# A change to a kernel

A Trainium2 kernel in raw Bass. Each change is traced through the code before it is run; then its result is given, and at the end why.

## The inputs

From the reference program:

~~~python
D_MODEL = 1024
BATCH = 1
SEQ = 256
DEPTH = 2
N_MIXERS = 4
N_PER_MIXER = tuple((DEPTH - m + N_MIXERS - 1) // N_MIXERS for m in range(N_MIXERS))
PLE_DIM = 256
ROPE_THETA = 10000.0
EPS = 1e-6
Q_BLOCK = 128
D_FF = (-((-8 * D_MODEL) // 3) + 255) // 256 * 256
GLA_HEADS = 4
GLA_DK = D_MODEL // 2
GLA_DV = D_MODEL
GLA_HK = GLA_DK // GLA_HEADS
GLA_HV = GLA_DV // GLA_HEADS
GLA_RANK = 16
GLA_TAU = 16.0
GLA_CHUNK = 64
GLA_IN = 2 * GLA_DK + 2 * GLA_DV + 2 * GLA_RANK
DIFF_HEAD_DIM = 64
DIFF_HEADS = D_MODEL // (2 * DIFF_HEAD_DIM)
DIFF_IN = 3 * D_MODEL
SSD_D_INNER = 2 * D_MODEL
SSD_HEAD_DIM = 64
SSD_HEADS = SSD_D_INNER // SSD_HEAD_DIM
SSD_GROUPS = 8
SSD_STATE = 128
SSD_CONV = 5
SSD_CHUNK = 128
SSD_CONV_DIM = SSD_D_INNER + 2 * SSD_GROUPS * SSD_STATE
SSD_IN = SSD_D_INNER + SSD_CONV_DIM + 2 * SSD_HEADS
DIL_PAIRS = ((128, 1), (512, 4), (2048, 16))
DIL_GROUPS = len(DIL_PAIRS)
DIL_HEADS = 16
DIL_HEAD_DIM = 64
DIL_WIDTH = DIL_HEADS * DIL_HEAD_DIM
def setup_inputs(seed=0):
    out = dict(first_inputs(seed))
    for name, value in second_inputs(seed + 1).items():
        if name != "x":
            out[name + "_2"] = value
    return out
def setup_inputs(seed=0):
    import zlib
    import numpy as np
    out = dict(_drawn_inputs(seed))
    spreads = {}
    factors = {'ple_norm': 4.369,
     'gla_b_gate_f': 8.0,
     'gla_b_gate_b': 8.0,
     'diff_lam_q1': 4.683,
     'diff_lam_k1': 6.922,
     'diff_lam_q2': 3.745,
     'diff_lam_k2': 6.36,
     'norm_g_2': 4.069,
     'q_norm_g_2': 8.0,
     'k_norm_g_2': 8.0}
    for name, (base, spread) in spreads.items():
        noise = np.random.default_rng([zlib.crc32(name.encode()), seed]).standard_normal(out[name].shape)
        drawn = base * np.exp(spread * noise) if base else spread * noise
        out[name] = jnp.asarray(drawn.astype(out[name].dtype))
    for name, factor in factors.items():
        out[name] = (out[name] * factor).astype(out[name].dtype)
    return out
~~~

## The kernel

This version passes the check below. Parts that the changes do not touch are left out, as marked.

~~~python
import math
from contextlib import ExitStack
import numpy as np
import concourse.bass as bass
from concourse import mybir
from concourse.alu_op_type import AluOpType as ALU
F32 = mybir.dt.float32
F32R = mybir.dt.float32r
U32 = mybir.dt.uint32
ACT = mybir.ActivationFunctionType
AXX = mybir.AxisListType.X
P = 128
SEQ, D = 256, 1024
TT = SEQ // P
KT = D // P
NW = 512
EPS = 1e-6
FF = (-((-8 * D) // 3) + 255) // 256 * 256
FKT = FF // P
FT = FF // 256
PLE = 256
HALF = D // 2
GLA_H, GLA_HK, GLA_HV, GLA_C, GLA_R = 4, 128, 256, 64, 16
GLA_K = GLA_H * GLA_HK
DF_H, DF_HD = 8, 64
LAMBDA_INIT = 0.8 - 0.6 * math.exp(-0.3)
MB_H, MB_HD = 16, 64
CONV_K = 3
IN, OUT = KT // 2, [KT // 4] * 4
LAYER = [IN] * FT + [FKT // 2] * 2 + [IN, 1] * 2
TILES = [1] + [IN] * 6 + [IN] * 2 + LAYER
GLA_IN, GLA_OUT, FFN_IN0 = 0, 7, 9
# ... lines 33 to 41 stand in the diff
TILES += [IN] * 8 + [IN] * 2
CV_OUT = CV_IN + 8
MB_IN = CV_OUT + 2
TILES += [IN] * 8 + OUT
MB_OUT = MB_IN + 8
END = [0]
for _n in TILES:
# ... lines 49 to 51 left out
AHEAD = 6
def plan(first, tiles, steps):
    base = END[first]
    found = [(base + u, 1, n, step, arg) for u, row in steps.items() for n, (step, arg) in enumerate(row)]
# ... lines 56 to 67 stand in the diff
    _steps.setdefault(_u, []).append(_step)
MB_PLAN = plan(MB_IN, 8, _steps)
MB_QK = (0, 1, 3, 4)
C_NORM, C_GLA, C_DF, C_QG, C_KG, C_CONV, N_COLS = 0, 64, 66, 67, 68, 69, 69 + KT * CONV_K
K_ID, K_TRI, K_MASK, K_COS, K_SIN, K_DIST, N_CONST = 0, 128, 384, 640, 768, 896, 896 + 384
R_GQ, R_GK, R_LAM, N_ROWS = 0, 128, 256, 512
T_BANKS = (4, 5, 6, 7)
class Count:
    def __init__(self, sem):
        self.sem, self.value, self.turn, self.rate = sem, {}, None, {}
    def up(self, name, by=1):
        self.value[name] = self.value.get(name, 0) + by
        return self.value[name]
    def wait(self, eng, name, value):
        if self.turn is not None:
            eng.wait_ge(self.sem(name), self.turn * self.rate[name] + value)
        elif value > 0:
            eng.wait_ge(self.sem(name), value)
    def enter(self, turn, rate):
        self.turn, self.rate, self.before = turn, rate, dict(self.value)
# ... lines 88 to 93 left out
def build(nc, stream, x, p, cols_d, rows_d, consts_d, wgate_d, out):
    ctx = ExitStack()
    with ctx:
        def sb(name, shape, dt=F32, scope=ctx):
            return scope.enter_context(nc.sbuf_tensor(name, shape, dt))
        sems = {}
        def sem(name):
            if name not in sems:
                sems[name] = ctx.enter_context(nc.semaphore(name))
            return sems[name]
        bank = [ctx.enter_context(nc.psum_tensor(f"bank{b}", [P, NW], F32)) for b in range(8)]
# ... lines 105 to 108 left out
        X = (sb("x_hi", [P, KT, SEQ], F32R), sb("x_lo", [P, KT, SEQ], F32R))
        Y = (sb("y_hi", [P, KT, SEQ], F32R), sb("y_lo", [P, KT, SEQ], F32R))
        PT = (sb("p_hi", [P, 2, SEQ], F32R), sb("p_lo", [P, 2, SEQ], F32R))
        p_tok = sb("p_tok", [P, 2, TT, PLE])
        cols = sb("cols", [P, N_COLS])
# ... lines 114 to 119 left out
        neg_half = sb("neg_half", [P, 16])
        rstd_q = sb("rstd_q", [P, TT])
        ident = consts[:, K_ID:K_ID + P]
# ... lines 123 to 127 left out
        qkT = sb("gla_qkT", [P, 2, GLA_H * SEQ], scope=s)
# ... lines 129 to 152 left out
        sig = sb("ple_gate", [P, TT, NW], scope=s)
        gated = sb("ple_gated", [P, TT, NW], scope=s)
        s.close()
# ... lines 156 to 173 stand in the diff
        cu = sb("cv_u", [P, 2, SEQ + CONV_K - 1], scope=s)
        cc = sb("cv_c", [P, 4, SEQ], scope=s)
        s.close()
        s = phase()
        mtok = sb("mb_tok", [P, 2, TT, NW], scope=s)
        msq = sb("mb_sq", [P, TT, NW], scope=s)
# ... lines 180 to 183 left out
        mss = sb("mb_ss", [P, 3, TT * 8], scope=s)
# ... lines 185 to 193 left out
        def layer(n):
            return (FFN_IN0, FFN_OUT0, PLE0) if n == 0 else (FFN_IN1, FFN_OUT1, PLE1)
        @block.sync
        def _(sp):
# ... lines 198 to 212 left out
            for half in range(2):
                sp.wait_ge(sem("h_new"), 28 + 2 * (half + 1))
                sp.dma_start(out.rearrange("(t p) d -> p t d", p=P)[:, :, half * HALF:(half + 1) * HALF],
                             h[:, :, half * HALF:(half + 1) * HALF]).then_inc(sem("out_done"), 16)
            sp.wait_ge(sem("out_done"), 32)
# ... lines 218 to 232 stand in the diff
                    .then_inc(sem("pool_step"), 1)
                c.wait(pool, "pool_step", c.up("pool_step"))
                power(ms[:, j, 0, :], ms[:, j, 1, :], rstd[:, j, :], TT, 1.0 / D).then_inc(sem("rstd"), 1)
            nc.gpsimd.memset(neg_half[:, :], -0.5).then_inc(sem("pool_step"), 1)
            c.wait(pool, "pool_step", c.up("pool_step"))
            row_norm(0)
            pool.wait_ge(sem("rstd"), 1)
            nc.gpsimd.tensor_scalar(rstd_q[:, :], rstd[:, 0, :], GLA_HK ** -0.5, None, ALU.mult)\
                .then_inc(sem("rstd_q"), 1)
            pool.wait_ge(sem("gla_sq"), TT * GLA_H)
# ... lines 243 to 255 stand in the diff
                pool.wait_ge(sem("mb_ss"), TT * (t + 1))
                power(mss[:, 0, :], mss[:, 1, :], mss[:, 2, :], TT * 8, 1.0 / MB_HD).then_inc(sem("mb_rstd"), 1)
        @block.scalar
        def _(act):
            c = Count(sem)
            pos = [0]
            A = nc.scalar.activation
            def split_to(end):
                for u in range(pos[0], min(end, UNITS)):
                    c.wait(act, f"raw{u % RAW}", 16 * (u // RAW + 1))
                    if u >= RING:
                        c.wait(act, "w_used", u - RING + 1)
                    w = 256 if u == 0 else 2 * NW
                    A(whi[:, u % RING, 0:w], raw[:, u % RAW, 0:w], ACT.Copy).then_inc(sem("w_hi"), 1)
                pos[0] = max(pos[0], min(end, UNITS))
            def lhs_hi(dst, gain, banks):
                for b in banks:
                    c.wait(act, "lhs_filled", c.up("lhs_filled"))
                    kt = 2 * (b - T_BANKS[0])
                    for k in range(2):
                        scale = 1.0 if gain is None else gain(kt + k)
                        last = A(dst[0][:, kt + k, :], bank[b][:, k * SEQ:(k + 1) * SEQ], ACT.Copy, scale=scale)
# ... lines 278 to 283 stand in the diff
                for t in range(TT):
                    c.wait(act, "stats", c.value.get("stats", 0))
                    A(junk[:, :], h[:, t, half * HALF:(half + 1) * HALF], ACT.Square,
                      accum_out=stats[:, j, half, t:t + 1]).then_inc(sem("stats"), 1)
                    c.up("stats")
            def next_lhs(j, dst, tile):
# ... lines 290 to 296 left out
            def evacuate(tile, j, dst, width, signal, func=ACT.Copy, scale=None):
                split_to(END[tile + 1] + AHEAD)
                act.wait_ge(sem("rstd"), j + 1)
                c.wait(act, "w_used", END[tile + 1])
                for t in range(TT):
                    A(dst(t), bank[2 * (tile % 2) + t][:, 0:width], func,
                      scale=(scale if scale is not None else rstd[:, j, :])[:, t:t + 1]).then_inc(sem(signal), 1)
# ... lines 304 to 339 left out
            for g in range(4):
                act.wait_ge(sem("gla_head"), 2 * (g // 2) + 2)
                for k in range(2):
                    c.wait(act, "gla_sq", c.value.get("gla_sq", 0))
                    hd = 2 * (g // 2) + k
                    A(junk[:, 0:GLA_HV], bank[2 * (g % 2) + g // 2][:, k * GLA_HV:(k + 1) * GLA_HV], ACT.Square,
                      accum_out=oss[:, 0, (g % 2) * GLA_H + hd:(g % 2) * GLA_H + hd + 1]).then_inc(sem("gla_sq"), 1)
                    c.up("gla_sq")
            lhs_hi(Y, lambda kt: cols[:, C_GLA + kt % 2:C_GLA + kt % 2 + 1], T_BANKS)
# ... lines 349 to 355 stand in the diff
                    for k in range(TT):
                        A(sg[:, (t - tin) % 2, k, :], bank[2 * (t % 2) + k][:, 0:256], ACT.Silu,
                          scale=rstd[:, j, k:k + 1]).then_inc(sem("ffn_silu"), 1)
# ... lines 359 to 383 left out
                for half in range(2):
# ... lines 385 to 392 left out
                    if half == 0:
                        split_to(END[t + 2] + 2 + AHEAD)
                        lhs_hi(Y if src is X else X, norm_gain(j + 1), (4, 5))
                        squares(j + 1, 0)
                split_to(END[tple + 4] + 1 + AHEAD)
# ... lines 398 to 458 stand in the diff
                c.wait(act, "w_used", END[t + 1])
                for k in range(TT):
                    A(cact[:, (t - CV_IN) % 2, k, 0, :], bank[2 * (t % 2) + k][:, 2 * P:3 * P], ACT.Copy,
                      scale=rstd[:, 6, k:k + 1])
                    A(cact[:, (t - CV_IN) % 2, k, 1, :], bank[2 * (t % 2) + k][:, 3 * P:4 * P], ACT.Silu,
                      scale=rstd[:, 6, k:k + 1]).then_inc(sem("cv_act"), 1)
# ... lines 465 to 483 left out
                        act.wait_ge(sem("mb_ss"), TT * m)
                    act.wait_ge(sem("mb_in"), TT * (t + 1))
                    for k in range(TT):
                        A(msq[:, k, :], mtok[:, m % 2, k, :], ACT.Square).then_inc(sem("mb_sq"), 1)
# ... lines 488 to 526 left out
        def _(dve):
# ... lines 528 to 530 left out
            def split_to(end):
                for u in range(pos[0], min(end, UNITS)):
                    c.wait(dve, "w_hi", u + 1)
                    w = 256 if u == 0 else 2 * NW
                    V.tensor_tensor(wlo[:, u % RING, 0:w], raw[:, u % RAW, 0:w],
                                    whi[:, u % RING, 0:w].bitcast(F32), ALU.subtract).then_inc(sem("w_lo"), 1)
                pos[0] = max(pos[0], min(end, UNITS))
# ... lines 538 to 544 left out
                            .then_inc(sem("lhs"), 1)
# ... lines 546 to 550 left out
                    last.then_inc(sem("lhs"), 1)
            def norm_gain(j):
                return lambda kt: cols[:, C_NORM + j * KT + kt:C_NORM + j * KT + kt + 1]
            def residual(tile, half):
                split_to(END[tile + 1] + AHEAD - 2)
                c.wait(dve, "w_used", END[tile + 1])
                for t in range(TT):
                    V.tensor_tensor(h[:, t, half * HALF:(half + 1) * HALF], h[:, t, half * HALF:(half + 1) * HALF],
                                    bank[2 * (tile % 2) + t][:, :], ALU.add).then_inc(sem("h_new"), 1)
            def mixer_out(tile, j, dst):
                residual(tile, 0)
                split_to(END[tile + 1] + 2 + AHEAD)
# ... lines 563 to 568 stand in the diff
            V.memset(zT[32:33, :], 1.0).then_inc(sem("gla_ones"), 1)
            split_to(END[2] + AHEAD)
            dve.wait_ge(sem("gla_zT_filled"), 1)
            V.tensor_copy(zT[0:32, :], bank[4][0:32, 0:SEQ]).then_inc(sem("gla_zT"), 1)
            split_to(END[3] + AHEAD)
            for g in range(4):
                dve.wait_ge(sem("gla_ln"), g + 1)
                V.scalar_tensor_tensor(la[:, g % 2, (g // 2) * GLA_K:(g // 2 + 1) * GLA_K], bank[T_BANKS[g]][:, :],
                                       0.0, gtmp[:, g, :], ALU.min, ALU.subtract).then_inc(sem("gla_la"), 1)
# ... lines 578 to 641 left out
                def product(t):
                    split_to(END[t + 1] + AHEAD)
                    for k in range(TT):
                        c.wait(dve, "ffn_silu", c.up("ffn_silu"))
                        V.scalar_tensor_tensor(mid[:, (t - tin) % 2, k, :], bank[2 * (t % 2) + k][:, 256:512],
                                               rstd[:, j, k:k + 1], sg[:, (t - tin) % 2, k, :],
                                               ALU.mult, ALU.mult).then_inc(sem("ffn_mid"), 1)
# ... lines 649 to 692 left out
                                        gated[:, k, :], ALU.add).then_inc(sem("h_new"), 1)
# ... lines 694 to 700 left out
            for w in range(2):
                for m in range(2):
# ... lines 703 to 707 left out
                    V.tensor_tensor(rot[:, w, 1, :, lo + HD2:hi], sin[:, :, HD2:DF_HD],
                                    g[:, 0:HD2].unsqueeze(1).to_broadcast([P, TT, HD2]), ALU.mult)\
                        .then_inc(sem("df_rot"), 1)
            lrow = rows[:, R_LAM:R_LAM + 4 * DF_HD].rearrange("p (a b e) -> p a b e", a=2, b=2)
            V.tensor_tensor(do[:, 0, 0:2 * DF_HD].rearrange("p (a e) -> p a e", a=2),
                            lrow[:, :, 0, :], lrow[:, :, 1, :], ALU.mult).then_inc(sem("df_lam"), 1)
# ... lines 714 to 720 stand in the diff
                                    AXX, ALU.add).then_inc(sem(sig_ss), 1)
            def head_unit(t, tok, ss, sig_rstd, signal):
                dve.wait_ge(sem(sig_rstd), t + 1)
                for k in range(TT):
# ... lines 725 to 743 stand in the diff
                                                   sn[:, m, u, :].unsqueeze(1).to_broadcast([P, 4, HD2]), ALU.mult)
                    last.then_inc(sem("df_swap"), 1)
                    dve.wait_ge(sem("df_swap"), TT * t + k + 1)
# ... lines 747 to 806 stand in the diff
                split_to(END[t + 1] + AHEAD)
                for k in range(TT):
                    c.wait(dve, "cv_act", c.up("cv_act"))
                    for m in range(2):
                        src = bank[2 * (t % 2) + k][:, (1 - m) * P:(2 - m) * P]
# ... lines 812 to 821 left out
                def step(ins):
                    ins.then_inc(sem("cv_step"), 1)
                    c.wait(dve, "cv_step", c.up("cv_step"))
# ... lines 825 to 878 left out
            def mb_y(g):
                dve.wait_ge(sem("mb_o"), 2 * (g + 1))
                dve.wait_ge(sem("mb_in"), TT * (7 + g))
                V.tensor_tensor(mz[:, :, g * NW:(g + 1) * NW], mz[:, :, g * NW:(g + 1) * NW],
                                mo[:, :, g * NW:(g + 1) * NW], ALU.mult).then_inc(sem("mb_y"), 1)
# ... lines 884 to 890 stand in the diff
                    mb_max(arg)
                elif step == "av" and arg % 4 == 3:
# ... lines 893 to 901 left out
        def _(pe):
# ... lines 903 to 905 left out
            def claim(b):
                if b in free:
                    c.wait(pe, *free[b])
            def product(tile, lhs, signal, kt0=0, need=None, hooks=(), width=NW, by=1, beside=None, part=None):
                pair = 2 * (tile % 2)
                hooks = dict(hooks)
                n = TILES[tile]
                for k in range(n):
                    if beside is not None:
                        beside(END[tile] + k)
                    if k in hooks:
                        hooks[k]()
# ... lines 918 to 925 stand in the diff
                    for t in range(TT):
                        for kk in range(each):
                            kt = kt0 + 2 * k + kk
# ... lines 929 to 938 left out
            def lhs_T(src, banks):
                need = []
                for b in banks:
                    claim(b)
                    for k in range(2):
                        for t in range(TT):
                            kt = 2 * (b - T_BANKS[0]) + k
# ... lines 946 to 949 left out
                    need.append(free[b])
                return need
# ... lines 952 to 962 stand in the diff
                product(tile + 1, lhs, signal, hooks=[(2, lambda: got.extend(h_T(0, version)))])
                return got
            pe.wait_ge(sem("consts_in"), 16)
            pe.wait_ge(sem("x_in"), 16)
            need = lhs_T(h, T_BANKS)
# ... lines 968 to 1137 left out
                c.up("h_new", 4)
                return half1
            half = ffn(0, X, got)
# ... lines 1141 to 1205 stand in the diff
                claim(b)
                for m in range(2):
                    for tt in range(TT):
# ... lines 1209 to 1292 left out
def _units(w, tiles):
    k = w.shape[0]
    return np.concatenate([w[:, t].reshape(k // 256, 2, P, NW).transpose(0, 2, 1, 3).reshape(k // 256, P, 2 * NW)
                           for t in tiles])
def _plain(n):
    return [slice(t, t + NW) for t in range(0, n, NW)]
def _ordered(width, *tiles):
    return [slice(t * width, (t + 1) * width) for t in tiles]
def _parts(w):
    return np.concatenate([_units(w[k:k + HALF], _plain(D)) for k in (0, HALF)])
# ... lines 1303 to 1309 left out
    up = same & (i[:, None] <= i[None, :])
    down = same & (i[:, None] >= i[None, :])
    strict = same & (i[:, None] > i[None, :])
    half = DF_HD // 2
# ... lines 1314 to 1322 left out
def kernel(**inputs):
# ... lines 1324 to 1330 left out
    def layer(n):
        gate, proj = _units(a["ple_w_gate"][n], _plain(D)), _units(a["ple_w_proj"][n], _plain(D))
        return [_units(a["ffn_w_in"][n], _grouped(2 * FF, 2, 256)), _units(a["ffn_w_out"][n], _plain(D)),
# ... lines 1334 to 1340 stand in the diff
             a["ple_norm"][1], a["norm_g_2"][0], a["norm_g_2"][1]]
    cols = np.concatenate(
        [g.reshape(-1, P).T for g in norms + [a["gla_g_out"][0], a["diff_g_sub"][0]]]
# ... lines 1344 to 1360 left out
~~~

## The check

Each version is built for the chip and then run in the instruction-level simulator with its race detector on. The run must end, and the outputs must be finite and agree with the reference within bounds. A version can fail by a data race, a semaphore race, a deadlock, NaN or inf, wrong values, a read of memory that it has not written, or a refusal by the build. The simulator fills memory that was never written with NaN and refuses most reads of bytes that still belong to an earlier tile. The race detector takes semaphore waits and drains, with what follows from them, as order. Queue order serves between TensorE's matmuls and transposes, except in the row-tile case below; on another engine it does not order a compute instruction's write after an earlier compute instruction's read, whatever the distance. It also counts as data races, when nothing orders them, two engines on one PSUM bank and 32-partition quadrant, reads included; two matmuls from different row tiles of one tiling mode into one bank and quadrant; and two Pool instructions in which different Q7 cores both read or both write the same 16 partitions, the cores being counted from each operand's start partition. A wait on an engine's compute instruction covers its earlier compute instructions. Most reads of SBUF or PSUM bytes last written under another tensor's name are refused, padding included.

## Change 1, to the kernel above

~~~diff
--- before.py
+++ after.py
@@ -33,9 +33,9 @@
 FFN_OUT0 = FFN_IN0 + FT
 PLE0 = FFN_OUT0 + 2
 DF_IN = PLE0 + 4
-TILES += [IN] * 6 + [IN] * 2 + LAYER
+TILES += [IN] * 6 + OUT + LAYER
 DF_OUT = DF_IN + 6
-FFN_IN1 = DF_OUT + 2
+FFN_IN1 = DF_OUT + 4
 FFN_OUT1 = FFN_IN1 + FT
 PLE1 = FFN_OUT1 + 2
 CV_IN = PLE1 + 4
@@ -56,12 +56,32 @@
     found += [(END[first + t + 1], 2, 0, "tile", t) for t in range(tiles)]
     return [(u, step, arg) for u, _, _, step, arg in sorted(found, key=lambda x: x[:3])]
 _steps = {1: [("second", 0)]}
+for _n, _u in enumerate(((5, 6, 8), (8, 10, 13), (13, 15, 17))):
+    for _step, _at in zip(("sums", "rope", "qkT"), _u):
+        _steps.setdefault(_at, []).append((_step, _n))
+_steps.setdefault(21, []).extend([("av", _h) for _h in range(4)] + [("osq", 0)])
+_steps.setdefault(25, [])
+for _h in range(DF_H):
+    _u = 14 + _h if _h < 4 else 15 + _h
+    for _step, _at in (("scores", _u), ("soft", _u + 1), ("aT", _u + 2)):
+        _steps.setdefault(_at, []).append((_step, _h))
+for _u, _step in ((16, "rope"), (18, "sums"), (18, "qkT")):
+    _steps[_u].append((_step, 3))
+_steps.setdefault(22, []).append(("osums", 0))
+_steps.setdefault(23, []).append(("norm", 0))
+_steps.setdefault(24, []).append(("half", 0))
+_steps[25].extend([("av", _h) for _h in range(4, DF_H)] + [("osq", 1)])
+_steps.setdefault(26, []).append(("osums", 1))
+_steps.setdefault(27, []).append(("norm", 1))
+_steps.setdefault(28, []).append(("half", 1))
+DF_PLAN = plan(DF_IN, 6, _steps)
+_steps = {1: [("second", 0)]}
 for _h in range(MB_H):
     _u = 12 + _h if _h < 8 else 16 + _h
     _pT = _u + (3 if _h < 12 else 2)
     for _step, _at in (("scores", _u), ("exp", _u + 1), ("pT", _pT), ("av", _pT + (2 if _h < 14 else 1))):
         _steps.setdefault(_at, []).append((_step, _h))
-for _n, _u in enumerate(((4, 6, 7), (8, 10, 11), (17, 19, 20), (20, 22, 23))):
+for _n, _u in enumerate(((4, 6, 8), (8, 10, 11), (17, 19, 20), (20, 22, 23))):
     for _step, _at in zip(("sums", "unit", "qkT"), _u):
         _steps.setdefault(_at, []).append((_step, _n))
 for _u, _step in ((29, ("z", 0)), (31, ("half", 0)), (34, ("z", 1)), (35, ("half", 1))):
@@ -156,18 +176,18 @@
         s = phase()
         dtok = sb("df_tok", [P, 2, TT, NW], scope=s)
         dsq = sb("df_sq", [P, TT, NW], scope=s)
-        dm2 = sb("df_m2", [P, TT, NW], scope=s)
+        dp = sb("df_p", [P, 2, 2, TT, SEQ], scope=s)
+        daT = sb("df_aT", [P, 4, NW], scope=s)
+        dm2 = sb("df_m2", [P, NW], scope=s)
         dT = sb("df_qkT", [P, 2, DF_H, SEQ], scope=s)
         dv = sb("df_v", [P, TT, D], scope=s)
         do = sb("df_o", [P, TT, D], scope=s)
         rot = sb("df_rot", [P, 2, 2, TT, P], scope=s)
         dss = sb("df_ss", [P, 3, TT * 8], scope=s)
-        dstat = sb("df_stat", [P, 2, 16], scope=s)
+        dqr = sb("df_q_rstd", [P, 2, TT * 8], scope=s)
+        dstat = sb("df_stat", [P, DF_H, 16], scope=s)
         lam = sb("df_lam", [P, 8], scope=s)
         s.close()
-        dp = dtok[:, :, :, :].rearrange("p a t n -> p (a t n)").rearrange("p (b c q k) -> p b c q k", b=2, c=2, q=TT)
-        da = dsq[:, :, :].rearrange("p b (q k) -> p b q k", q=TT)
-        daT = dm2
         s = phase()
         cact = sb("cv_act", [P, 2, TT, 2, P], scope=s)
         cprod = sb("cv_prod", [P, 2, TT, 2, P], scope=s)
@@ -218,15 +238,12 @@
         @block.gpsimd
         def _(pool):
             c = Count(sem)
-            def power(src, mean, dst, n, scale, gain=None):
-                nc.gpsimd.tensor_scalar(mean, src, scale, EPS, ALU.mult, ALU.add).then_inc(sem("pool_step"), 1)
+            def step(ins):
+                ins.then_inc(sem("pool_step"), 1)
                 c.wait(pool, "pool_step", c.up("pool_step"))
-                last = nc.gpsimd.tensor_tensor(dst, mean, neg_half[:, 0:n], ALU.pow)
-                if gain is not None:
-                    last.then_inc(sem("pool_step"), 1)
-                    c.wait(pool, "pool_step", c.up("pool_step"))
-                    last = nc.gpsimd.tensor_scalar(dst, dst, gain, None, ALU.mult)
-                return last
+            def power(src, mean, dst, n, scale, eps=EPS):
+                step(nc.gpsimd.tensor_scalar(mean, src, scale, eps, ALU.mult, ALU.add))
+                return nc.gpsimd.tensor_tensor(dst, mean, neg_half[:, 0:n], ALU.pow)
             def row_norm(j):
                 pool.wait_ge(sem("stats"), 4 * (j + 1))
                 nc.gpsimd.tensor_tensor(ms[:, j, 0, :], stats[:, j, 0, :], stats[:, j, 1, :], ALU.add)\
@@ -243,13 +260,25 @@
             power(oss[:, 0, :], oss[:, 1, :], oss[:, 2, :], TT * GLA_H, 1.0 / GLA_HV).then_inc(sem("gla_rstd"), 1)
             for j in (1, 2, 3):
                 row_norm(j)
-            for t in range(4):
-                pool.wait_ge(sem("df_ss"), TT * (t + 1))
-                power(dss[:, 0, :], dss[:, 1, :], dss[:, 2, :], TT * 8, 1.0 / DF_HD).then_inc(sem("df_rstd"), 1)
+            for m in range(4):
+                pool.wait_ge(sem("df_ss"), TT * (m + 1))
+                dst, by = (dqr[:, m // 3, :], DF_HD ** 0.5) if m in (0, 3) else (dss[:, 2, :], 1.0)
+                power(dss[:, 0, :], dss[:, 1, :], dst, TT * 8, by * by / DF_HD, by * by * EPS)\
+                    .then_inc(sem("df_rstd"), 1)
             for g in range(2):
+                r0 = dstat[:, 4 * g:4 * g + 4, 12:14].rearrange("p a q -> p q a")
+                view = [dss[:, n, 0:8].rearrange("p (q a) -> p q a", q=TT) for n in range(3)]
+                pool.wait_ge(sem("df_recip"), 2 * 4 * (g + 1))
+                if g == 0:
+                    pool.wait_ge(sem("df_rstd"), 4)
+                else:
+                    pool.wait_ge(sem("df_y"), 1)
+                step(nc.gpsimd.tensor_tensor(view[1], r0, r0, ALU.mult))
                 pool.wait_ge(sem("df_oss"), TT * (g + 1))
-                power(dss[:, 0, 0:8], dss[:, 1, 0:8], dss[:, 2, 0:8], 8, 1.0 / (2 * DF_HD), 1.0 - LAMBDA_INIT)\
-                    .then_inc(sem("df_orstd"), 1)
+                step(nc.gpsimd.tensor_tensor(view[0], view[0], view[1], ALU.mult))
+                by = 1.0 / (1.0 - LAMBDA_INIT)
+                step(power(dss[:, 0, 0:8], dss[:, 1, 0:8], dss[:, 2, 0:8], 8, by * by / (2 * DF_HD), by * by * EPS))
+                nc.gpsimd.tensor_tensor(view[2], view[2], r0, ALU.mult).then_inc(sem("df_orstd"), 1)
             for j in (4, 5, 6, 7):
                 row_norm(j)
             for t in range(4):
@@ -278,6 +307,13 @@
                     last.then_inc(sem("lhs_hi"), 1)
             def norm_gain(j):
                 return lambda kt: cols[:, C_NORM + j * KT + kt:C_NORM + j * KT + kt + 1]
+            def mixer_lhs(j, dst, out):
+                split_to(END[out + 4] - 1 + AHEAD + 1)
+                lhs_hi(dst, norm_gain(j), (4, 5))
+                squares(j, 0)
+                split_to(END[out + 4] + 1 + AHEAD)
+                lhs_hi(dst, norm_gain(j), (6, 7))
+                squares(j, 1)
             def squares(j, half):
                 if j:
                     act.wait_ge(sem("h_new"), 4 * (j - 1) + 2 * (half + 1))
@@ -349,7 +385,10 @@
             def ffn(n, src):
                 tin, tout, tple = layer(n)
                 j = 3 * n + 1
-                next_lhs(j, src, tin - 2)
+                if n == 0:
+                    next_lhs(j, src, tin - 2)
+                else:
+                    mixer_lhs(j, src, tin - 4)
                 def tile(t):
                     split_to(END[t + 1] + AHEAD)
                     c.wait(act, "w_used", END[t + 1])
@@ -398,61 +437,68 @@
                 lhs_hi(Y if src is X else X, norm_gain(j + 1), (6, 7))
                 squares(j + 1, 1)
             ffn(0, X)
-            for t in range(6):
-                dst = (lambda k, t=t: dtok[:, t % 2, k, :]) if t < 4 else \
-                    (lambda k, t=t: dv[:, k, (t - 4) * NW:(t - 3) * NW])
-                split_to(END[DF_IN + t] + 1 + AHEAD)
-                if 2 <= t < 4:
+            def df_tile(t):
+                if t >= 4:
+                    evacuate(DF_IN + t, 3, lambda k: dv[:, k, (t - 4) * NW:(t - 3) * NW], NW, "df_in")
+                    return
+                if t >= 2:
                     act.wait_ge(sem("df_T_filled"), 2 * (t - 1))
-                if t >= 2:
-                    for b in range(2):
-                        g = 2 * (t - 2) + b
-                        act.wait_ge(sem("df_T_filled"), g + 1)
-                        hd = 4 * ((t - 2) % 2) + 2 * b
-                        A(dT[:, (t - 2) // 2, hd:hd + 2, :],
-                          bank[T_BANKS[g % 4]][:, :].rearrange("p (a s) -> p a s", a=2), ACT.Copy)\
-                            .then_inc(sem("df_T"), 1)
-                evacuate(DF_IN + t, 3, dst, NW, "df_in")
-                if t < 4:
-                    if t:
-                        act.wait_ge(sem("df_ss"), TT * t)
-                    act.wait_ge(sem("df_in"), TT * (t + 1))
-                    for k in range(TT):
-                        A(dsq[:, k, :], dtok[:, t % 2, k, :], ACT.Square).then_inc(sem("df_sq"), 1)
+                evacuate(DF_IN + t, 3, lambda k: dtok[:, t % 2, k, :], NW, "df_in")
+                if t:
+                    act.wait_ge(sem("df_ss"), TT * t)
+                act.wait_ge(sem("df_in"), TT * (t + 1))
+                for k in range(TT):
+                    A(dsq[:, k, :], dtok[:, t % 2, k, :], ACT.Square).then_inc(sem("df_sq"), 1)
+            def df_qkT(t):
+                for b in range(2):
+                    act.wait_ge(sem("df_T_filled"), 2 * t + b + 1)
+                    hd = 4 * (t // 2) + 2 * b
+                    A(dT[:, (0, 1, 1, 0)[t], hd:hd + 2, :], bank[6 + b][:, :].rearrange("p (a s) -> p a s", a=2),
+                      ACT.Copy).then_inc(sem("df_T"), 1)
             def df_exp(hd):
-                act.wait_ge(sem("df_max"), 3 * (hd + 1))
                 if hd >= 2:
-                    act.wait_ge(sem("df_a"), 2 * (hd - 1))
+                    act.wait_ge(sem("df_aT_filled"), hd - 1)
                 for m in range(2):
+                    act.wait_ge(sem("df_max"), 4 * hd + 2 * (m + 1))
                     for q in range(TT):
-                        A(dp[:, hd % 2, m, q, :], bank[T_BANKS[2 * (hd % 2) + m]][:, q * SEQ:(q + 1) * SEQ], ACT.Exp,
-                          scale=DF_HD ** -0.5, bias=dstat[:, hd % 2, 4 + 2 * m + q:5 + 2 * m + q],
-                          accum_out=dstat[:, hd % 2, 8 + 2 * m + q:9 + 2 * m + q]).then_inc(sem("df_exp"), 1)
+                        col = q * 8 + 2 * (hd % 4) + m
+                        A(dp[:, hd % 2, m, q, :], bank[4 + m][:, q * SEQ:(q + 1) * SEQ], ACT.Exp,
+                          scale=dqr[:, hd // 4, col:col + 1], bias=dstat[:, hd, 4 + 2 * m + q:5 + 2 * m + q],
+                          accum_out=dstat[:, hd, 8 + 2 * m + q:9 + 2 * m + q]).then_inc(sem("df_exp"), 1)
             def df_copy(hd):
                 act.wait_ge(sem("df_aT_filled"), hd + 1)
-                if hd >= 2:
-                    act.wait_ge(sem("df_av"), hd - 1)
-                A(daT[:, hd % 2, :], bank[hd % 2][:, :], ACT.Copy).then_inc(sem("df_aT"), 1)
-            act.wait_ge(sem("df_lam"), 2)
-            A(lam[:, 2:4], lam[:, 0:2], ACT.Exp).then_inc(sem("df_lamexp"), 1)
-            df_exp(0)
-            for hd in range(DF_H):
-                if hd + 1 < DF_H:
-                    df_exp(hd + 1)
-                df_copy(hd)
-                if hd % 4 == 3:
-                    act.wait_ge(sem("df_av"), hd + 1)
-                    g = hd // 4
-                    for q in range(TT):
-                        A(do[:, q, g * NW:(g + 1) * NW], bank[2 + q][:, :], ACT.Copy).then_inc(sem("df_o"), 1)
-            for g in range(2):
-                act.wait_ge(sem("df_a"), 2 * DF_H)
-                act.wait_ge(sem("df_o"), TT * (g + 1))
+                if hd >= 4:
+                    act.wait_ge(sem("df_av"), hd - 3)
+                A(daT[:, hd % 4, :], bank[6][:, :], ACT.Copy).then_inc(sem("df_aT"), 1)
+            def df_out(hd):
+                act.wait_ge(sem("df_av"), hd + 1)
+                A(do[:, :, (hd - 1) * P:(hd + 1) * P], bank[7 - hd // 2 % 2][:, :].rearrange("p (q n) -> p q n", q=TT),
+                  ACT.Copy).then_inc(sem("df_o"), 1)
+            def df_osq(g):
+                act.wait_ge(sem("df_ss"), TT * 4)
+                act.wait_ge(sem("df_o"), 2 * (g + 1))
                 if g:
                     act.wait_ge(sem("df_oss"), TT * g)
                 for q in range(TT):
                     A(dsq[:, q, :], do[:, q, g * NW:(g + 1) * NW], ACT.Square).then_inc(sem("df_osq"), 1)
-            lhs_hi(X, lambda kt: cols[:, C_DF:C_DF + 1], T_BANKS)
+            act.wait_ge(sem("df_lam"), 2)
+            A(lam[:, 2:4], lam[:, 0:2], ACT.Exp).then_inc(sem("df_lamexp"), 1)
+            for u, step, arg in DF_PLAN:
+                split_to(u + AHEAD + 1)
+                if step == "tile":
+                    df_tile(arg)
+                elif step == "qkT":
+                    df_qkT(arg)
+                elif step == "scores":
+                    df_exp(arg)
+                elif step == "aT":
+                    df_copy(arg)
+                elif step == "av" and arg % 2 == 1:
+                    df_out(arg)
+                elif step == "osq":
+                    df_osq(arg)
+                elif step == "half":
+                    lhs_hi(X, lambda kt: cols[:, C_DF:C_DF + 1], (4, 5) if arg == 0 else (6, 7))
             ffn(1, Y)
             def conv_tile(t):
                 split_to(END[t + 1] + AHEAD)
@@ -563,6 +609,13 @@
                 lhs_lo(dst, norm_gain(j), (4, 5))
                 residual(tile + 1, 1)
                 split_to(END[tile + 2] + 1 + AHEAD)
+                lhs_lo(dst, norm_gain(j), (6, 7))
+            def parts_out(out, j, dst):
+                residual(out + 2, 0)
+                split_to(END[out + 4] - 1 + AHEAD)
+                lhs_lo(dst, norm_gain(j), (4, 5))
+                residual(out + 3, 1)
+                split_to(END[out + 4] + 1 + AHEAD)
                 lhs_lo(dst, norm_gain(j), (6, 7))
             dve.wait_ge(sem("cols_in"), 16)
             lhs_lo(X, norm_gain(0), T_BANKS)
@@ -714,7 +767,9 @@
             dve.wait_ge(sem("df_lam"), 1)
             V.tensor_reduce(lam[:, 0:2], do[:, 0, 0:2 * DF_HD].rearrange("p (a e) -> p a e", a=2), AXX, ALU.add)\
                 .then_inc(sem("df_lam"), 1)
-            def head_sums(t, sq, ss, sig_sq, sig_ss):
+            def head_sums(t, sq, ss, sig_sq, sig_ss, sig_rstd):
+                if t:
+                    dve.wait_ge(sem(sig_rstd), t)
                 dve.wait_ge(sem(sig_sq), TT * (t + 1))
                 for k in range(TT):
                     V.tensor_reduce(ss[:, 0, k * 8:(k + 1) * 8], sq[:, k, :].rearrange("p (a e) -> p a e", a=8),
@@ -725,19 +780,19 @@
                     x3 = tok[:, t % 2, k, :].rearrange("p (a e) -> p a e", a=8)
                     V.tensor_tensor(x3, x3, ss[:, 2, k * 8:(k + 1) * 8].unsqueeze(2).to_broadcast([P, 8, NW // 8]),
                                     ALU.mult).then_inc(sem(signal), 1)
-            dve.wait_ge(sem("df_rot"), 4)
-            for t in range(4):
-                split_to(END[DF_IN + t + 1] + AHEAD)
-                head_sums(t, dsq, dss, "df_sq", "df_ss")
-                split_to(END[DF_IN + t + 1] + AHEAD + 1)
-                head_unit(t, dtok, dss, "df_rstd", "df_unit")
-                w = t // 2
+            def df_rope(t):
+                w = (0, 1, 1, 0)[t]
+                if w:
+                    head_unit(t, dtok, dss, "df_rstd", "df_unit")
+                else:
+                    dve.wait_ge(sem("df_sq"), TT * (t + 1))
                 for k in range(TT):
                     xt = dtok[:, t % 2, k, :]
                     x4 = xt.rearrange("p (a u e) -> p a u e", a=8, u=2)
-                    m4 = dm2[:, k, :].rearrange("p (a u e) -> p a u e", a=8, u=2)
+                    m4 = dm2[:, :].rearrange("p (a u e) -> p a u e", a=8, u=2)
                     sn = rot[:, w, 1, k, :].rearrange("p (m u e) -> p m u e", m=2, u=2)
-                    dve.wait_ge(sem("df_unit"), TT * t + k + 1)
+                    if w:
+                        dve.wait_ge(sem("df_unit"), TT * (t - 1) + k + 1)
                     for u in range(2):
                         for m in range(2):
                             last = V.tensor_tensor(m4[:, m:8:2, u, :], x4[:, m:8:2, 1 - u, :],
@@ -747,60 +802,71 @@
                     V.tensor_tensor(xt.rearrange("p (a e) -> p a e", a=4), xt.rearrange("p (a e) -> p a e", a=4),
                                     rot[:, w, 0, k, :].unsqueeze(1).to_broadcast([P, 4, P]), ALU.mult)\
                         .then_inc(sem("df_cos"), 1)
-                for k in range(TT):
                     dve.wait_ge(sem("df_cos"), TT * t + k + 1)
-                    V.tensor_tensor(dtok[:, t % 2, k, :], dtok[:, t % 2, k, :], dm2[:, k, :], ALU.add)\
-                        .then_inc(sem("df_rope"), 1)
-            split_to(END[DF_IN + 6] + AHEAD - 2)
-            dve.wait_ge(sem("df_lamexp"), 1)
-            V.tensor_tensor(lam[:, 4:5], lam[:, 3:4], lam[:, 2:3], ALU.subtract).then_inc(sem("df_lam"), 1)
-            dve.wait_ge(sem("df_lam"), 3)
-            V.tensor_scalar(lam[:, 5:6], lam[:, 4:5], LAMBDA_INIT, None, ALU.subtract).then_inc(sem("df_lam"), 1)
-            dve.wait_ge(sem("df_lam"), 4)
+                    V.tensor_tensor(xt, xt, dm2[:, :], ALU.add).then_inc(sem("df_rope"), 1)
+                    dve.wait_ge(sem("df_rope"), TT * t + k + 1)
+            def df_lambda():
+                dve.wait_ge(sem("df_lamexp"), 1)
+                V.tensor_tensor(lam[:, 4:5], lam[:, 3:4], lam[:, 2:3], ALU.subtract).then_inc(sem("df_lam"), 1)
+                dve.wait_ge(sem("df_lam"), 3)
+                V.tensor_scalar(lam[:, 5:6], lam[:, 4:5], LAMBDA_INIT, None, ALU.subtract).then_inc(sem("df_lam"), 1)
+                dve.wait_ge(sem("df_lam"), 4)
             def df_max(hd):
-                stt = dstat[:, hd % 2, :]
-                if hd >= 2:
-                    dve.wait_ge(sem("df_recip"), 2 * (hd - 1))
+                stt = dstat[:, hd, :]
+                factors = dqr[:, hd // 4, :].rearrange("p (q a m) -> p q a m", q=TT, a=4)
+                if hd % 4 == 0:
+                    dve.wait_ge(sem("df_rstd"), (1, 4)[hd // 4])
                 for m in range(2):
                     dve.wait_ge(sem("df_scores"), 2 * hd + m + 1)
-                    V.tensor_reduce(stt[:, 2 * m:2 * m + 2],
-                                    bank[T_BANKS[2 * (hd % 2) + m]][:, :].rearrange("p (q k) -> p q k", q=TT),
+                    V.tensor_reduce(stt[:, 2 * m:2 * m + 2], bank[4 + m][:, :].rearrange("p (q k) -> p q k", q=TT),
                                     AXX, ALU.max).then_inc(sem("df_max"), 1)
-                dve.wait_ge(sem("df_max"), 3 * hd + 2)
-                V.tensor_scalar(stt[:, 4:8], stt[:, 0:4], -DF_HD ** -0.5, None, ALU.mult).then_inc(sem("df_max"), 1)
-            def df_a(hd):
-                stt = dstat[:, hd % 2, :]
+                    dve.wait_ge(sem("df_max"), 4 * hd + 2 * m + 1)
+                    V.scalar_tensor_tensor(stt[:, 4 + 2 * m:6 + 2 * m], stt[:, 2 * m:2 * m + 2], -1.0,
+                                           factors[:, :, hd % 4, m], ALU.mult, ALU.mult).then_inc(sem("df_max"), 1)
+            def df_soft(hd):
+                stt = dstat[:, hd, :]
                 dve.wait_ge(sem("df_exp"), 4 * (hd + 1))
                 V.reciprocal(stt[:, 12:16], stt[:, 8:12]).then_inc(sem("df_recip"), 1)
                 dve.wait_ge(sem("df_recip"), 2 * hd + 1)
-                V.tensor_scalar(stt[:, 0:2], stt[:, 14:16], lam[:, 5:6], None, ALU.mult).then_inc(sem("df_recip"), 1)
+                V.scalar_tensor_tensor(stt[:, 0:2], stt[:, 14:16], lam[:, 5:6], stt[:, 8:10], ALU.mult, ALU.mult)\
+                    .then_inc(sem("df_recip"), 1)
                 dve.wait_ge(sem("df_recip"), 2 * hd + 2)
                 for q in range(TT):
-                    V.tensor_scalar(dp[:, hd % 2, 1, q, :], dp[:, hd % 2, 1, q, :], stt[:, q:q + 1], None, ALU.mult)\
-                        .then_inc(sem("df_p1"), 1)
-                if hd >= 2:
-                    dve.wait_ge(sem("df_aT_filled"), hd - 1)
-                for q in range(TT):
-                    dve.wait_ge(sem("df_p1"), TT * hd + q + 1)
-                    V.scalar_tensor_tensor(da[:, hd % 2, q, :], dp[:, hd % 2, 0, q, :], stt[:, 12 + q:13 + q],
-                                           dp[:, hd % 2, 1, q, :], ALU.mult, ALU.add).then_inc(sem("df_a"), 1)
-            df_max(0)
-            for hd in range(DF_H):
-                if hd + 1 < DF_H:
-                    df_max(hd + 1)
-                df_a(hd)
-            for g in range(2):
+                    V.scalar_tensor_tensor(dp[:, hd % 2, 0, q, :], dp[:, hd % 2, 1, q, :], stt[:, q:q + 1],
+                                           dp[:, hd % 2, 0, q, :], ALU.mult, ALU.add).then_inc(sem("df_a"), 1)
+            def df_osums(g):
                 dve.wait_ge(sem("df_osq"), TT * (g + 1))
+                dve.wait_ge(sem("df_rstd"), 4)
+                if g:
+                    dve.wait_ge(sem("df_orstd"), g)
                 for q in range(TT):
                     V.tensor_reduce(dss[:, 0, q * 4:(q + 1) * 4], dsq[:, q, :].rearrange("p (a e) -> p a e", a=4),
                                     AXX, ALU.add).then_inc(sem("df_oss"), 1)
+            def df_y(g):
                 dve.wait_ge(sem("df_orstd"), g + 1)
-                for q in range(TT):
-                    o3 = do[:, q, g * NW:(g + 1) * NW].rearrange("p (a e) -> p a e", a=4)
-                    V.tensor_tensor(o3, o3, dss[:, 2, q * 4:(q + 1) * 4].unsqueeze(2).to_broadcast([P, 4, P]),
-                                    ALU.mult).then_inc(sem("df_y"), 1)
-            lhs_lo(X, lambda kt: cols[:, C_DF:C_DF + 1], T_BANKS)
-            mixer_out(DF_OUT, 4, Y)
+                o4 = do[:, :, g * NW:(g + 1) * NW].rearrange("p q (a e) -> p q a e", a=4)
+                f4 = dss[:, 2, 0:8].rearrange("p (q a) -> p q a", q=TT)
+                V.tensor_tensor(o4, o4, f4.unsqueeze(3).to_broadcast([P, TT, 4, P]), ALU.mult)\
+                    .then_inc(sem("df_y"), 1)
+            dve.wait_ge(sem("df_rot"), 4)
+            df_lambda()
+            for u, step, arg in DF_PLAN:
+                split_to(u + AHEAD)
+                if step == "sums":
+                    head_sums(arg, dsq, dss, "df_sq", "df_ss", "df_rstd")
+                elif step == "rope":
+                    df_rope(arg)
+                elif step == "scores":
+                    df_max(arg)
+                elif step == "soft":
+                    df_soft(arg)
+                elif step == "osums":
+                    df_osums(arg)
+                elif step == "norm":
+                    df_y(arg)
+                elif step == "half":
+                    lhs_lo(X, lambda kt: cols[:, C_DF:C_DF + 1], (4, 5) if arg == 0 else (6, 7))
+            parts_out(DF_OUT, 4, Y)
             ffn(1, Y)
             V.memset(cu[:, :, 0:CONV_K - 1], 0.0).then_inc(sem("cv_pad"), 1)
             def conv_product(t):
@@ -884,7 +950,7 @@
             for u, step, arg in MB_PLAN:
                 split_to(u + AHEAD)
                 if step == "sums":
-                    head_sums(arg, msq, mss, "mb_sq", "mb_ss")
+                    head_sums(arg, msq, mss, "mb_sq", "mb_ss", "mb_rstd")
                 elif step == "unit":
                     head_unit(arg, mtok, mss, "mb_rstd", "mb_unit")
                 elif step == "scores":
@@ -918,8 +984,8 @@
                     if k == 0 and part != 1:
                         claim(pair)
                         claim(pair + 1)
-                    if need is not None and need[k] is not None:
-                        c.wait(pe, *need[k])
+                    if need is not None and need[kt0 // 2 + k] is not None:
+                        c.wait(pe, *need[kt0 // 2 + k])
                     u = END[tile] + k
                     c.wait(pe, "w_lo", u + 1)
                     each = 2 if width == NW else KT
@@ -952,11 +1018,14 @@
             def h_T(half, version):
                 pe.wait_ge(sem("h_new"), 4 * (version - 1) + 2 * (half + 1))
                 return lhs_T(h, (4, 5) if half == 0 else (6, 7))
-            def parts(tile, lhs, need, beside):
+            def parts(tile, lhs, need, beside, version=None):
+                got = []
                 for part in range(2):
                     for t in range(2):
+                        hooks = [(1, lambda: got.extend(h_T(0, version)))] if version and part == t == 1 else ()
                         product(tile + 2 * part + t, lhs, "h_new" if part else None, kt0=4 * part, part=part,
-                                need=need[2 * part:] if t == 0 else None, beside=beside)
+                                need=need if t == 0 else None, beside=beside, hooks=hooks)
+                return got
             def chained(tile, lhs, signal, version, need=None, hooks=()):
                 got = []
                 product(tile, lhs, signal, need=need, hooks=hooks)
@@ -1141,65 +1210,70 @@
             def df_T(t):
                 pe.wait_ge(sem("df_rope"), TT * (t + 1))
                 for b in range(2):
-                    g = 2 * t + b
-                    claim(T_BANKS[g % 4])
+                    claim(6 + b)
                     for k in range(2):
                         for tt in range(TT):
-                            last = T.transpose(bank[T_BANKS[g % 4]][:, k * SEQ + tt * P:k * SEQ + (tt + 1) * P],
+                            last = T.transpose(bank[6 + b][:, k * SEQ + tt * P:k * SEQ + (tt + 1) * P],
                                                dtok[:, t % 2, tt, (2 * b + k) * P:(2 * b + k + 1) * P], ident)
                     last.then_inc(sem("df_T_filled"), 1)
-                    free[T_BANKS[g % 4]] = ("df_T", g + 1)
-            more = list(half) + [None, None]
-            def df_second():
-                more[2:4] = h_T(1, 3)
-            product(DF_IN, Y, "df_in", need=more, hooks=[(1, df_second)])
-            product(DF_IN + 1, Y, "df_in")
-            for t in range(2, 6):
-                product(DF_IN + t, Y, "df_in", hooks=[(1, lambda t=t: df_T(t - 2))])
+                    free[6 + b] = ("df_T", 2 * t + b + 1)
             def df_scores(hd):
+                if hd % 4 == 0:
+                    pe.wait_ge(sem("df_T"), 4 * (hd // 4 + 1))
                 for m in range(2):
-                    b = T_BANKS[2 * (hd % 2) + m]
-                    claim(b)
+                    claim(4 + m)
                     r = slice(m * DF_HD, (m + 1) * DF_HD)
                     for q in range(TT):
-                        last = T.matmul(bank[b][:, q * SEQ:(q + 1) * SEQ], dT[r, 0, hd, q * P:(q + 1) * P],
+                        last = T.matmul(bank[4 + m][:, q * SEQ:(q + 1) * SEQ], dT[r, 0, hd, q * P:(q + 1) * P],
                                         dT[r, 1, hd, :], start=True, stop=True)
                     last.then_inc(sem("df_scores"), 1)
-                    free[b] = ("df_exp", 4 * hd + 2 * (m + 1))
+                    free[4 + m] = ("df_exp", 4 * hd + 2 * (m + 1))
             def df_aT(hd):
                 pe.wait_ge(sem("df_a"), TT * (hd + 1))
-                claim(hd % 2)
+                claim(6)
                 for k in range(TT):
                     for q in range(TT):
-                        last = T.transpose(bank[hd % 2][:, k * SEQ + q * P:k * SEQ + (q + 1) * P],
-                                           da[:, hd % 2, q, k * P:(k + 1) * P], ident)
+                        last = T.transpose(bank[6][:, k * SEQ + q * P:k * SEQ + (q + 1) * P],
+                                           dp[:, hd % 2, 0, q, k * P:(k + 1) * P], ident)
                 last.then_inc(sem("df_aT_filled"), 1)
-                free[hd % 2] = ("df_aT", hd + 1)
+                free[6] = ("df_aT", hd + 1)
             def df_av(hd):
                 pe.wait_ge(sem("df_aT"), hd + 1)
+                b = 7 - hd // 2 % 2
+                if hd % 4 == 0:
+                    pe.wait_ge(sem("df_in"), TT * (5 + hd // 4))
+                if hd % 2 == 0:
+                    claim(b)
                 for q in range(TT):
-                    if hd % 4 == 0:
-                        claim(2 + q)
                     for k in range(TT):
-                        last = T.matmul(bank[2 + q][:, (hd % 4) * P:(hd % 4 + 1) * P],
-                                        daT[:, hd % 2, k * SEQ + q * P:k * SEQ + (q + 1) * P],
+                        last = T.matmul(bank[b][:, q * SEQ + (hd % 2) * P:q * SEQ + (hd % 2 + 1) * P],
+                                        daT[:, hd % 4, k * SEQ + q * P:k * SEQ + (q + 1) * P],
                                         dv[:, k, hd * P:(hd + 1) * P], start=k == 0, stop=k == TT - 1)
-                    if hd % 4 == 3:
-                        free[2 + q] = ("df_o", TT * (hd // 4) + q + 1)
                 last.then_inc(sem("df_av"), 1)
-            pe.wait_ge(sem("df_T"), 8)
-            pe.wait_ge(sem("df_in"), 12)
-            df_scores(0)
-            df_scores(1)
-            for hd in range(DF_H):
-                df_aT(hd)
-                if hd + 2 < DF_H:
-                    df_scores(hd + 2)
-                df_av(hd)
-            pe.wait_ge(sem("df_y"), 4)
-            need = lhs_T(do, T_BANKS)
-            got = chained(DF_OUT, X, "h_new", 4, need=need)
-            half = ffn(1, Y, got)
+                if hd % 2 == 1:
+                    free[b] = ("df_o", hd // 2 + 1)
+            df_half0, df_halves = list(half) + [None, None], [None] * 4
+            def df_beside(u):
+                for at, step, arg in DF_PLAN:
+                    if at != u:
+                        continue
+                    if step == "second":
+                        df_half0[2:4] = h_T(1, 3)
+                    elif step == "qkT":
+                        df_T(arg)
+                    elif step == "scores":
+                        df_scores(arg)
+                    elif step == "aT":
+                        df_aT(arg)
+                    elif step == "av":
+                        df_av(arg)
+                    elif step == "half":
+                        pe.wait_ge(sem("df_y"), arg + 1)
+                        df_halves[2 * arg:2 * arg + 2] = lhs_T(do, (4, 5) if arg == 0 else (6, 7))
+            product(DF_IN, Y, "df_in", need=df_half0, beside=df_beside)
+            for t in range(1, 6):
+                product(DF_IN + t, Y, "df_in", beside=df_beside)
+            half = ffn(1, Y, parts(DF_OUT, X, df_halves, df_beside, 4))
             def cv_T(t):
                 b = T_BANKS[(t - CV_IN) % 2]
                 c.wait(pe, "cv_prod", TT * (t - CV_IN + 1))
@@ -1334,7 +1408,7 @@
                 gate[:KT // 2], proj[:1], gate[KT // 2:], proj[1:]]
     stream = np.concatenate(
         [first, _units(gla, _plain(3 * D)), _units(a["gla_w_out"][0], _plain(D))] + layer(0)
-        + [_units(a["diff_w_in"][0], _plain(3 * D)), _units(a["diff_w_out"][0], _plain(D))] + layer(1)
+        + [_units(a["diff_w_in"][0], _ordered(NW, 0, 2, 3, 1, 4, 5)), _parts(a["diff_w_out"][0])] + layer(1)
         + [_units(a["conv_w_in_2"][0], _grouped(4 * D, 4, P)), _units(a["conv_w_out_2"][0], _plain(D)),
            _units(a["attn_w_in_2"][0], _ordered(NW, 0, 2, 4, 1, 3, 5, 6, 7)), _parts(a["attn_w_out_2"][0])])
     norms = [a["norm_mix"][0], a["norm_ffn"][0], a["ple_norm"][0], a["norm_mix"][1], a["norm_ffn"][1],
~~~

### Trace

1. Hunks in order.
   - TILES/FFN_IN1: DF_OUT becomes four tiles of 2 units.
   - Plans: new DF_PLAN; MB's first qkT moves from 7 to 8.
   - SBUF: `dp`, `daT` and `dqr` get their own bytes, `dm2` is halved, `dstat` is per head, and the views `da` and `daT` go.
   - Pool: `power` takes eps; q factors go to `dqr`; the output norm uses `df_recip` and `df_y`.
   - ACT: `mixer_lhs`, and the DF section driven by the plan on banks 4 to 7.
   - DVE: `parts_out`, `head_sums` with an rstd wait, rope, max, soft, osums, y.
   - PE: `need[kt0 // 2 + k]`, `parts` with a version hook, DF functions on banks 4 to 7.
   - Host: `_ordered(NW, 0, 2, 3, 1, 4, 5)` and `_parts(a["diff_w_out"][0])`.

2. The plan by relative unit: 1 second0; 5 sums0; 6 rope0; 8 qkT0, sums1; 10 rope1; 13 qkT1, sums2; 14 scores0; 15 rope2, soft0, scores1; 16 aT0, soft1, scores2, rope3; 17 qkT2, aT1, soft2, scores3; 18 aT2, soft3, sums3, qkT3; 19 aT3, scores4; 20 soft4, scores5; 21 av0-3, osq0, aT4, soft5, scores6; 22 aT5, soft6, scores7, osums0; 23 aT6, soft7, norm0; 24 aT7, half0; 25 av4-7, osq1; 26 osums1; 27 norm1; 28 half1. Tile evacuations come last at 4, 8, 12, 16, 20, 24. The DF input has units 0-23 and the output 24-31, so 28 is the first unit of part 1.

3. Is rope3 at 16 a cycle? DVE waits `df_sq` 8 there, which ACT gives after tile 3, behind copy0 and exp2. exp2 needs `df_aT_filled` 1 and `df_max` 12. PE aT0 needs `df_a` 2 from soft0 at 15, and max2 precedes rope3 on DVE. PE needs only unit 15 finished for tile 3. No cycle. PE aT1 at 17 needs soft1, also before rope3.

4. Order of q and k tiles. Stream columns 0, 2, 3, 1 are q0, k0, k1, q1. `(0, 1, 1, 0)[t]` selects q, k, k, q, and `4 * (t // 2)` gives heads 0, 0, 4, 4. scores0 waits `df_T` 4, that is t=0 and 1; scores4 waits 8, and qkT3 is at 18. Correct.

5. `dtok` reuse: tile 2 waits `df_T_filled` 2 and tile 3 waits 4. `dsq` waits `df_ss` 2t. In rope, `df_unit` is 1, 2 for t=1 and 3, 4 for t=2, matching `TT * (t - 1) + k + 1`. The single `dm2` is rewritten only after `df_rope` TT*t+k+1, so the earlier read is closed. A q tile changed in place waits `df_sq`, so ACT has read it.

6. Bank 6 walk: T0, T1 (free df_T 3), aT0 (claim df_T 3), T2 (claim df_aT 1), aT1 (claim df_T 5), aT2, T3 (claim df_aT 3), aT3 (claim df_T 7), av2 (claim df_aT 4), aT4 (claim df_o 2), through aT7, then av6 (claim df_aT 8), half1 (claim df_o 4). ACT consumes in that order: at 17 qkT2 then copy1, at 18 copy2 then qkT3. Bank 7: T3, av0, av4 (claim df_o 1), half1 (df_o 3). Start flags clear bits only after each earlier k-chain in the bank has closed, and completed data stays; the Trainium skill's PSUM page says first_mm clears bits and not data.

7. Banks 4 and 5: scores write, `df_max` is read by DVE, and exp waits `4 * hd + 2 * (m + 1)`, which covers the reduce and the bias. The next claim waits `df_exp` 4hd+2(m+1), hence DVE's read too. The two 64-row halves go to different banks. half0 claims df_exp 30 and 32, signalled at 22.

8. `dp` slot reuse: exp(hd) waits `df_aT_filled` hd-1, so aT(hd-2) is done and, before it, soft(hd-2). `daT` slot: copy4 waits `df_av` 1. `stt[:, 0:2]` is overwritten after `df_exp`, itself after `df_max`, which closes the same-engine read.

9. Arithmetic. For q, by=8: (sum + 64 eps)^-0.5 equals rstd/8, which is rstd times the score scale. The column q*8+2*(hd%4)+m matches the sums layout, and query rows are the partitions. `lam[:, 5:6]` is minus lambda, so dp0 + dp1*r1*lam*s0 is s0 times the old value. Pool multiplies the sums by r0 squared, applies by=1/(1-LI) to scale and eps, then multiplies by r0. That cancels s0 and gives (1-LI)*rstd. Correct.

10. Pool and `dss`. g=0 waits `df_rstd` 4 before writing view 1; each Pool step is waited. osums(0) waits `df_rstd` 4, osums(1) waits `df_orstd` 1. g=1 waits `df_y` 1 before view 2 changes. `df_recip` 8 and 16 are the second increments of heads 3 and 7. All operands start at partition 0 in SBUF. `df_y` uses patterns of three free dimensions; the Trainium skill describes the tensor_tensor layout as three 3-D patterns, so this fits if the partition is counted apart.

11. `do`: out(1) fills columns 0-255 from bank 7, out(3) 256-511 from bank 6; osq waits `df_o` 2. `df_y` follows osq through osums and Pool. PE waits `df_y` g+1, one increment each. The lambda scratch in `do` is read before `df_lam` 2, and ACT waits for that.

12. Output parts. kt0=0 uses need[0..1]; kt0=4 uses need[2..3], filled by `beside` at 28 before it is tested, in the same list object. The MB call keeps its meaning. Tile parity repeats, so part 1 adds into the pairs of part 0. At unit 26 the claim needs tile 5, evacuated by ACT at 24 after half0; av4 needs `df_in` 12, the same event. Neither waits on a later PE unit.

13. Hook at unit 31: h_T(0, 4) waits `h_new` 14. DVE residual(out+2, 0) needs `w_used` 30 and w_hi up to 34; ACT at the last item has split to 35. Then DVE wants w_hi 37 and ACT has 38 to issue, with `w_used` by RING, whose value is left out; PE reaches 31 without any of that. The fill order 4, 5, 6, 7 agrees on all engines.

14. `head_sums` for MB waits `mb_rstd` t, given once per tile by Pool before. qkT0 at 8 still precedes tile 3 at 16, which reuses its `mtok` slot.

15. Space: the DF phase goes from about 52 to about 66 KiB. The fixed part and other phases are left out, so no total can be formed. Each new buffer is written by ACT or DVE under its own name before it is read.

16. No fault met. The riskiest new access is the in-place `dp` combine with its two-slot reuse, closed by `act.wait_ge(sem("df_aT_filled"), hd - 1)`. What remains is the unseen space total and ring depth. The forecast is a pass.

Verdict before the run: it passes the check (chance of passing: 79 in 100).

### Result

The version passed the check.

## Why change 1 passed

A near version failed with a data race:

~~~text
RaceCondition: Single-core race (core 0)
WRITE(df_ss) without proper synchronization with prior op READ(df_ss) which is Pool instruction #22, but this WRITE is only synchronized with Pool instructions through #21.
Prior Instruction I-149 :  PL TensorScalarPtr wait:S[df_ss]>=2 out=[dt.float32@df_ss_set+16:[[48, 128], [1, 16]]] in=[dt.float32@df_ss_set:[[48, 128], [1, 16]], 1, 0.000064] op0=AluOpType.mult reverse0=False op1=AluOpType.add reverse1=False apply_transpose=False is_tensor_scalar_addr=False is_scalar_tensor_tensor=False is_tensor_tensor_scan=False negate_second_output=False  update:S[pool_step]++1
[cut]
~~~

From that version to this one (the hunks that bear on the fault; 8 others are left out):

~~~diff
--- before.py
+++ after.py
@@ -764,5 +768,7 @@
             V.tensor_reduce(lam[:, 0:2], do[:, 0, 0:2 * DF_HD].rearrange("p (a e) -> p a e", a=2), AXX, ALU.add)\
                 .then_inc(sem("df_lam"), 1)
-            def head_sums(t, sq, ss, sig_sq, sig_ss):
+            def head_sums(t, sq, ss, sig_sq, sig_ss, sig_rstd):
+                if t:
+                    dve.wait_ge(sem(sig_rstd), t)
                 dve.wait_ge(sem(sig_sq), TT * (t + 1))
                 for k in range(TT):
@@ -847,5 +854,5 @@
                 split_to(u + AHEAD)
                 if step == "sums":
-                    head_sums(arg, dsq, dss, "df_sq", "df_ss")
+                    head_sums(arg, dsq, dss, "df_sq", "df_ss", "df_rstd")
                 elif step == "rope":
                     df_rope(arg)
~~~

The riskiest place is `dss[:, 0, ...]`, one slot that DVE rewrites for every tile while Pool reads it. Before the change `head_unit` ran for all four tiles, and its `dve.wait_ge(sem(sig_rstd), t + 1)` put Pool's read before the next sums. `df_rope` now calls `head_unit` only `if w:`, so q tile 0 loses that wait.

In `DF_PLAN`, sums0 stands at 5, rope0 at 6 and sums1 at 8. `df_max(0)` waits on `df_rstd` only at 14. The `df_sq` wait orders ACT's squares, not Pool.

The near version's `head_sums` had no such wait. Its message names a WRITE of `df_ss` against the read by I-149, Pool #22, whose `wait:S[df_ss]>=2` marks m = 0. The writer is not named and is likely the first `tensor_reduce` of sums1.

Here `if t: dve.wait_ge(sem(sig_rstd), t)` waits for `df_rstd` 1 before sums1. That increment sits on the pow after the read, and a wait on an engine's compute instruction covers its earlier compute instructions. Sums2 and sums3 were already behind rope1 and rope2, and the MB tiles behind `head_unit`.

The deciding rule, that a write must be ordered after another engine's earlier read, comes from the check and the message. The Trainium skill's overview likewise calls unsynced concurrent access to one memory a real hazard.

On a chip. No chip run of this version is shown, and a pass in the simulator leaves that open.

The trace in hindsight. The forecast was right, but no step closed the deciding risk. Step 10 followed `dss` only from the output norm on. Step 14 treated the new `head_sums` wait for MB alone, where `head_unit` already waits on `mb_rstd`. The loss for q tile 0 was never examined, and step 16 ranked the `dp` combine as riskiest.

Step 15 is false in "written by ACT or DVE": `dqr` is written by Pool, through `nc.gpsimd.tensor_tensor(dst, ...)` in `power` for m = 0 and 3.

Steps 13 and 15 left ring depth and total space open because those lines are not printed. The pass settles both for this build and simulator run.

To carry over. When a change skips a helper for some tiles, list the waits inside that helper and check each single-slot buffer whose next write relied on them, here `dss` between sums0 and sums1.
